# A change to a kernel

A Trainium2 kernel in Tile for eight cores. Each change is traced through the code before it is run; then its result is given, and at the end why.

## The inputs

From the reference program:

~~~python
D_MODEL = 2048
BATCH = 1
SEQ = 256
DEPTH = 1
CHUNK = 64
D_BRANCH = D_MODEL // 2
HEAD_DIM = 64
RWKV_HEADS = D_BRANCH // HEAD_DIM
ATTN_HEADS = D_BRANCH // HEAD_DIM
LORA_DECAY = 64
LORA_ICLR = 64
DECAY_SCALE = 0.606531
PAST_CHUNKS = 8
PAST = PAST_CHUNKS * CHUNK
BAND = (PAST_CHUNKS + 1) * CHUNK
REL_CLIP = 256
N_BRANCH = 2
NORM_EPS = 1e-6
GN_EPS = 64e-5
IN_SIZES = (D_BRANCH,) * 8 + (D_MODEL,) * 2
D_IN = sum(IN_SIZES)
kernel_name = "hybrid_rwkv7_chunkattn_gated_block"
_first_inputs = setup_float32
_narrow_inputs = setup_float32
~~~

The reference program's inputs, by name, type and shape, before any split over the cores:

~~~text
x: bfloat16 [1, 256, 2048]
pre_norm_g: bfloat16 [1, 2048]
post_norm_g: bfloat16 [1, 2048]
w_in: bfloat16 [1, 2048, 12288]
mu_rkv: bfloat16 [1, 3, 1024]
mu_wa: bfloat16 [1, 2, 2048]
w0: bfloat16 [1, 1024]
w1: bfloat16 [1, 2048, 64]
w2: bfloat16 [1, 64, 1024]
a0: bfloat16 [1, 1024]
a1: bfloat16 [1, 2048, 64]
a2: bfloat16 [1, 64, 1024]
k_k: bfloat16 [1, 1024]
k_a: bfloat16 [1, 1024]
r_k: bfloat16 [1, 16, 64]
ln_x_g: bfloat16 [1, 1024]
ln_x_b: bfloat16 [1, 1024]
rel_bias: bfloat16 [1, 16, 513]
w_branch_rwkv: bfloat16 [1, 1024, 2048]
w_branch_attn: bfloat16 [1, 1024, 2048]
b_merge: bfloat16 [1, 2, 2048]
w_out: bfloat16 [1, 2048, 2048]
~~~

## The kernel

This version passes the check below.

~~~python
from concourse import mybir
import concourse.bass as bass
BF = mybir.dt.bfloat16
F = mybir.dt.float32
A = mybir.AluOpType
AF = mybir.ActivationFunctionType
X = mybir.AxisListType.X
GROUPS = [list(range(8))]
DECAY = 0.606531
def input_shard_spec():
    a = ("core_a", "core_b", "hbm")
    return {
        "mu_rkv": (None, None, a),
        "w0": (None, a), "a0": (None, a), "k_k": (None, a), "k_a": (None, a),
        "ln_x_g": (None, a), "ln_x_b": (None, a),
        "w2": (None, None, a), "a2": (None, None, a),
        "r_k": (None, a, None), "rel_bias": (None, a, None),
        "w_branch_rwkv": (None, None, a), "w_branch_attn": (None, None, a),
        "b_merge": (None, None, a), "w_out": (None, None, a),
        "post_norm_g": (None, a),
    }
def kernel(tc, ins, outs):
    with tc.sbuf_pool(name="sb", bufs=1) as sb, tc.psum_pool(name="ps", bufs=1) as pp:
        with tc.manual_schedule(engines={mybir.EngineType.PE}):
            _body(tc, ins, outs, sb, pp)
def _body(tc, ins, outs, sb, pp):
    nc = tc.nc
    V, S, P, PE = nc.vector, nc.scalar, nc.gpsimd, nc.tensor
    out = outs[0]
    TAGS = {"w_r": "wr", "evr0": "wr", "w_k": "wk", "eva": "wk",
            "w_qa": "wqa", "evo0": "wqa", "w_ka": "wka", "evo1": "wka"}
    def T(shape, dt, name):
        return sb.tile(shape, dt, name=name, tag=TAGS.get(name, name))
    BUFS = {"c": 2, "pj": 2, "at": 2, "inv": 2}
    def PS(tag, dt=F):
        return pp.tile([128, 512 if dt == F else 1024], dt, name=tag, tag=tag, bufs=BUFS[tag])
    def mm(o, l, r, start=True, stop=True, **k):
        PE.matmul(o, l, r, start=start, stop=stop, **k)
    gm = T([12, 512], BF, "gm")
    nc.scalar.dma_start(out=gm[0:4, :], in_=ins["pre_norm_g"][0].rearrange("(q c) -> q c", q=4))
    nc.scalar.dma_start(out=gm[4:12, :], in_=ins["mu_wa"][0].rearrange("b (q c) -> (b q) c", q=4))
    xv = ins["x"][0].rearrange("(t p) d -> p t d", p=128)
    xq = [T([128, 2, 512], BF, f"x{q}") for q in range(4)]
    w1a1 = T([128, 2, 16, 64], BF, "w1a1")
    def load_x(q):
        nc.sync.dma_start(out=xq[q][:], in_=xv[:, :, 512 * q:512 * q + 512])
    load_x(0)
    for b, n in enumerate(("w1", "a1")):
        nc.sync.dma_start(out=w1a1[:, b].rearrange("p (q i) c -> p q i c", q=4),
                          in_=ins[n][0].rearrange("(q p i) c -> p q i c", q=4, p=128))
    for q in (1, 2, 3):
        load_x(q)
    pid = nc.sync.partition_id()
    rows = T([32, 128], BF, "rows")
    w2a2 = T([128, 128], BF, "w2a2")
    tiny = [(w2a2[0:64, :], ins["w2"][0]), (w2a2[64:128, :], ins["a2"][0]), (rows[0:3, :], ins["mu_rkv"][0])]
    late = []
    for i, n in enumerate(["w0", "a0", "k_k", "k_a", "ln_x_g", "ln_x_b"]):
        (tiny if i < 3 else late).append((rows[3 + i:4 + i, :], ins[n][:, :]))
    late.append((rows[9:10, :], ins["r_k"].rearrange("o h n -> o (h n)")))
    late.append((rows[10:14, :], ins["b_merge"][0].rearrange("b (t p) -> (b t) p", p=128)))
    wv = ins["w_in"][0].rearrange("(q p i) c -> p q i c", q=4, p=128)
    wg = {}
    def load_w(name, j):
        wg[name] = T([128, 16, 128], BF, "w_" + name)
        for q in range(4):
            nc.sync.dma_start(out=wg[name][:, 4 * q:4 * q + 4], in_=wv[:, q, :, bass.ds(pid * 128 + j * 1024, 128)])
            if late and q % 2:
                for _ in range(2 if len(late) > 1 else 1):
                    o, i = late.pop(0)
                    nc.sync.dma_start(out=o, in_=i)
    load_w("k", 1)
    load_w("v", 2)
    load_w("r", 0)
    load_w("qa", 4)
    load_w("ka", 5)
    load_w("zr", 3)
    wb = {}
    def load_m(n, j):
        wg[n] = T([128, 16, 256], BF, "w_" + n)
        for q in range(4):
            nc.sync.dma_start(out=wg[n][:, 4 * q:4 * q + 4], in_=wv[:, q, :, bass.ds(pid * 256 + 8192 + j * 2048, 256)])
    def load_b(n, key):
        wb[n] = T([128, 8, 256], BF, "wb_" + n)
        nc.sync.dma_start(out=wb[n][:], in_=ins[key][0].rearrange("(r p) c -> p r c", p=128))
    bw = T([128, 2, 384], BF, "bw")
    rb = ins["rel_bias"]
    for h in range(2):
        rbv = rb[0, h:h + 1, 1:2]
        nc.sync.dma_start(out=bw[:, h, :], in_=bass.AP(rbv.tensor, rbv.offset, [[1, 128], [1, 384]]))
    load_w("va", 6)
    load_w("za", 7)
    load_m("ma", 1)
    load_b("a", "w_branch_attn")
    load_m("mr", 0)
    load_b("r", "w_branch_rwkv")
    wo = T([128, 16, 256], BF, "wo")
    nc.sync.dma_start(out=wo[:], in_=ins["w_out"][0].rearrange("(k p) c -> p k c", p=128))
    gpb = T([128, 256], BF, "gpb")
    gpv = ins["post_norm_g"]
    nc.sync.dma_start(out=gpb[:], in_=gpv[0:1, :].to_broadcast([128, 256]))
    ones = T([128, 128], BF, "ones")
    ident = T([128, 128], BF, "ident")
    V.memset(ones[:], 1.0)
    P.affine_select(ident[:], ones[:], [[-1, 128]], A.is_equal, 0.0, base=0, channel_multiplier=1)
    I32 = mybir.dt.int32
    ti, si, xi = (T([128, 64], I32, n) for n in ("ti", "si", "xi"))
    P.iota(ti[:], [[1, 64]], base=0, channel_multiplier=0)
    P.iota(si[:], [[0, 64]], base=0, channel_multiplier=1)
    V.tensor_scalar(si[:], si[:], 63, None, A.bitwise_and)
    V.tensor_tensor(xi[:], ti[:], si[:], A.bitwise_xor)
    tf, sf, xf = (T([128, 64], F, n) for n in ("tf", "sf", "xf"))
    for o_, i_ in ((tf, ti), (sf, si), (xf, xi)):
        V.tensor_copy(o_[:], i_[:])
    mskT = T([128, 2, 64], BF, "mskT")
    V.tensor_tensor(mskT[:, 0, :], tf[:], sf[:], A.is_gt)
    V.tensor_tensor(mskT[:, 1, :], tf[:], sf[:], A.is_ge)
    V.tensor_tensor(xf[:], xf[:], mskT[:, 0, :], A.mult)
    for o, i in tiny:
        P.dma_start(out=o, in_=i)
    onesb = T([128, 512], BF, "onesb")
    V.memset(onesb[:], 1.0)
    onesf = T([128, 128], F, "onesf")
    V.memset(onesf[:], 1.0)
    identf = T([128, 128], F, "identf")
    V.tensor_copy(identf[:], ident[:])
    neghalf = T([128, 2], F, "neghalf")
    V.memset(neghalf[:], -0.5)
    bones = T([128, 128], BF, "bones")
    V.memset(bones[:], 0.0)
    V.memset(bones[0:64, 0:64], 1.0)
    V.memset(bones[64:128, 64:128], 1.0)
    hsel = T([128, 2], BF, "hsel")
    V.memset(hsel[:], 0.0)
    V.memset(hsel[0:64, 0:1], 1.0)
    V.memset(hsel[64:128, 1:2], 1.0)
    zeros = T([128, 128], BF, "zeros")
    V.memset(zeros[:], 0.0)
    cmat = T([128, 128], BF, "cmat")
    V.scalar_tensor_tensor(cmat[:], bones[:], -1.0 / 64, ident[:], A.mult, A.add)
    identc2 = T([128, 2, 64], BF, "identc2")
    for i in range(2):
        V.tensor_tensor(identc2[:, i], ident[:, 0:64], ident[:, 64:128], A.add)
    lev = [1, 2, 4, 8, 16, 32]
    lm = {}
    rst = T([128, 4, 65], F, "rst")
    V.memset(rst[:], 1.0)
    V.memset(rst[:, :, 0:1], 0.0)
    hT = T([128, 16, 256], BF, "hT")
    g32 = T([128, 4, 4], F, "g32")
    muwa = T([128, 2, 4, 4], BF, "muwa")
    ssq = T([128, 2, 4], F, "ssq")
    junk = T([128, 512], BF, "junk")
    junka = T([128, 512], BF, "junka")
    wd = T([128, 2, 16, 64], BF, "wd")
    lba = T([128, 257], BF, "lba")
    V.memset(lba[:, 0:1], 0.0)
    E = mybir.EngineType
    warm = T([128, 2], BF, "warm")
    S.activation(warm[:], ones[:, 0:2], AF.Tanh)
    with tc.manual_schedule(engines={E.PE, E.Activation, E.DVE}):
        wps = PS("pj")
        for _ in range(6):
            mm(wps[:, 0:512], ones[:], onesb[:])
        gps = PS("c", BF)
        gpv = gps[:, 0:48].rearrange("p (i n) -> p i n", i=4)
        for i in range(4):
            PE.transpose(gpv[:, i, :], gm[0:12, i::4], ident[0:12, 0:12])
        V.tensor_copy(g32[:], gpv[:, :, 0:4].rearrange("p i q -> p q i"))
        V.tensor_copy(muwa[:], gpv[:, :, 4:12].rearrange("p i (b q) -> p b q i", b=2))
        mu16 = muwa[:].rearrange("p b q i -> p b (q i)")
        def turn(q):
            tps = PS("c", BF), PS("at", BF)
            for i in range(4):
                tpv = tps[i // 2][:, 0:512].rearrange("p (k t) -> p k t", k=2)
                for j in range(2):
                    PE.transpose(tpv[:, i % 2, 128 * j:128 * j + 128], xq[q][:, j, i::4], ident[:])
            return [t[:, 0:512].rearrange("p (k t) -> p k t", k=2) for t in tps]
        def turn_s(q, tp):
            for i in range(2):
                S.activation(hT[:, 4 * q + i, :], tp[0][:, i, :], AF.Copy, scale=g32[:, q, i:i + 1])
        def turn_v(q, tp):
            V.tensor_tensor(hT[:, 4 * q + 2:4 * q + 4, :], tp[1], g32[:, q, 2:4].unsqueeze(2).to_broadcast([128, 2, 256]), A.mult)
        def stat(e, q, j):
            xs_ = xq[q][:, j, :]
            if e is S:
                S.activation(junka[:], xs_, AF.Square, accum_out=ssq[:, j, q:q + 1])
            else:
                V.scalar_tensor_tensor(junk[:], xs_, 1.0, xs_, A.mult, A.mult, accum_out=ssq[:, j, q:q + 1])
        lp1, lp0 = PS("inv"), PS("inv")
        def lora(l, w, q):
            for k in range(4 * q, 4 * q + 4):
                for b in range(2):
                    mm(l[64 * b:64 * b + 64, 0:256], w[:, b, k, :], hT[:, k, :], start=(k == 0), stop=(k == 15))
        def warm_up(n):
            for _ in range(n):
                mm(wps[:, 0:512], ones[:], onesb[:])
        t0 = turn(0)
        warm_up(2)
        stat(S, 0, 0)
        turn_s(0, t0)
        V.tensor_tensor(wd[:, 0], w1a1[:, 0], mu16[:, 0].unsqueeze(2).to_broadcast([128, 16, 64]), A.mult)
        P.tensor_tensor(wd[:, 1], w1a1[:, 1], mu16[:, 1].unsqueeze(2).to_broadcast([128, 16, 64]), A.mult)
        turn_v(0, t0)
        t1 = turn(1)
        stat(S, 0, 1)
        turn_s(1, t1)
        turn_v(1, t1)
        stat(V, 1, 0)
        stat(V, 1, 1)
        lora(lp0, w1a1, 0)
        t2 = turn(2)
        turn_s(2, t2)
        turn_v(2, t2)
        lora(lp1, wd, 0)
        t3 = turn(3)
        turn_s(3, t3)
        turn_v(3, t3)
        stat(V, 2, 0)
        stat(S, 2, 1)
        stat(V, 3, 0)
        stat(S, 3, 1)
        lora(lp0, w1a1, 1)
        lora(lp1, wd, 1)
        for q in (2, 3):
            lora(lp0, w1a1, q)
            lora(lp1, wd, q)
        rstd = T([128, 2], F, "rstd")
        V.tensor_reduce(rstd[:], ssq[:], X, A.add)
        V.tensor_scalar(rstd[:], rstd[:], 1.0 / 2048, 1e-6, A.mult, A.add)
        P.tensor_tensor(rstd[:], rstd[:], neghalf[:], A.pow)
        dg = T([128, 2, 128], F, "dg")
        for j in range(2):
            V.tensor_scalar(dg[:, j, :], identf[:], rstd[:, j:j + 1], None, A.mult)
    cb = {}
    for b in lev:
        cb[b] = T([128, 64], BF, f"cb{b}")
        P.tensor_scalar(cb[b][:], xf[:], float(b), None, A.is_ge)
    for b in lev:
        if b == 32:
            lm[b] = cb[b]
        else:
            lm[b] = T([128, 64], BF, f"lm{b}")
            P.tensor_tensor(lm[b][:], cb[b][:], cb[2 * b][:], A.subtract)
    rbc = T([128, 256], F, "rbc")
    def rbc_matmul():
        rps = PS("c")
        mm(rps[:, 0:256], onesf[:], dg[:].rearrange("p a b -> p (a b)"))
        S.activation(rbc[:], rps[:, 0:256], AF.Copy)
    queue = []
    def fill(n):
        while n > 0 and queue:
            try:
                n -= next(queue[0])
            except StopIteration:
                queue.pop(0)
    held = []
    def flush():
        while held:
            held.pop(0)()
    def drain():
        fill(1 << 20)
    def gproj(w, done, hold=False):
        ps = PS("pj")
        for k_ in range(16):
            mm(ps[:, 0:256], w[:, k_, :], hT[:, k_, :], start=(k_ == 0), stop=(k_ == 15))
            if k_ < 15:
                yield 1
        if hold:
            held.append(lambda: done(ps))
        else:
            done(ps)
        yield 1
    raws, shf = {}, {}
    for n in "kvr":
        raws[n] = T([128, 257], F, "raw_" + n)
        V.memset(raws[n][:, 0:1], 0.0)
    def raw(n, ps):
        idx = "rkv".index(n)
        V.tensor_tensor(raws[n][:, 1:257], ps[:, 0:256], rbc[:], A.mult)
        tmp = T([128, 256], F, "tmp_" + n)
        S.activation(tmp[:], raws[n][:, 1:257], AF.Copy, scale=vec2[:, idx:idx + 1])
        return tmp
    def mix(n, tmp):
        idx = "rkv".index(n)
        shf[n] = T([128, 256], BF, "t_" + n)
        V.scalar_tensor_tensor(shf[n][:], raws[n][:, 0:256], MU(idx), tmp[:], A.mult, A.add)
    def shifted(n):
        return gproj(wg[n], lambda ps: mix(n, raw(n, ps)), hold=True)
    pk = PS("pj")
    for k_ in range(8):
        mm(pk[:, 0:256], wg["k"][:, k_, :], hT[:, k_, :], start=(k_ == 0), stop=False)
    vps = PS("at", BF)
    PE.transpose(vps[:, 0:14], rows[0:14, :], ident[0:14, 0:14])
    vec = T([128, 14], F, "vec")
    V.tensor_copy(vec[:], vps[:, 0:14])
    MU = lambda i: vec[:, i:i + 1]
    KK, KA, LG, LB = vec[:, 5:6], vec[:, 6:7], vec[:, 7:8], vec[:, 8:9]
    vec2 = T([128, 10], F, "vec2")
    V.tensor_scalar(vec2[:, 0:3], vec[:, 0:3], -1.0, 1.0, A.mult, A.add)
    V.tensor_scalar(vec2[:, 3:5], vec[:, 3:5], 0.5, None, A.mult)
    V.tensor_scalar(vec2[:, 5:6], KA, 0.5, None, A.mult)
    V.tensor_scalar(vec2[:, 6:7], KA, -0.5, 1.0, A.mult, A.add)
    bmh = T([128, 4], F, "bmh")
    V.tensor_scalar(bmh[:], vec[:, 10:14], 0.5, None, A.mult)
    rkones = T([128, 128], BF, "rkones")
    V.tensor_scalar(rkones[:], bones[:], vec[:, 9:10], None, A.mult)
    qT, kT = T([128, 256], BF, "qT"), T([128, 256], BF, "kT")
    va = T([128, 2, 128], BF, "va")
    ready = set()
    def need(n):
        while n not in ready:
            fill(1)
    def done_q(ps):
        V.scalar_tensor_tensor(qT[:], ps[:, 0:256], 0.125, rbc[:], A.mult, A.mult)
    def done_k(ps):
        V.tensor_tensor(kT[:], ps[:, 0:256], rbc[:], A.mult)
        ready.add("ka")
    def gva():
        for j in range(2):
            ps = PS("pj")
            for kb in range(16):
                mm(ps[:, 0:128], hT[:, kb, 128 * j:128 * j + 128], wg["va"][:, kb, :], start=(kb == 0), stop=(kb == 15))
                if kb < 15:
                    yield 0.5
            S.activation(va[:, j, :], ps[:, 0:128], AF.Copy, scale=rstd[:, j:j + 1])
            if j:
                ready.add("va")
            yield 0.5
    sil = {}
    def gsilu(n):
        def done(ps):
            zs = T([128, 256], F, "zs_" + n)
            V.tensor_tensor(zs[:], ps[:, 0:256], rbc[:], A.mult)
            th = T([128, 256], F, "th_" + n)
            S.activation(th[:], zs[:], AF.Tanh, scale=0.5)
            sil[n] = T([128, 256], F, "sl_" + n)
            V.scalar_tensor_tensor(sil[n][:], th[:], 1.0, zs[:], A.add, A.mult)
        return gproj(wg[n], done)
    tg = {n: T([128, 2, 256], F, "tg" + n) for n in ("ma", "mr")}
    hg = T([128, 2, 256], F, "hg")
    def ggate(n, j):
        bi, js = (0 if n == "mr" else 1), slice(128 * j, 128 * j + 128)
        ps = PS("pj")
        pv = ps[:, 0:256].rearrange("p (c t) -> p c t", c=2)
        for ct in range(2):
            for k_ in range(16):
                mm(pv[:, ct, :], wg[n][:, k_, 128 * ct:128 * ct + 128], hT[:, k_, js], start=(k_ == 0), stop=(k_ == 15))
                if (ct, k_) != (1, 15):
                    yield 0.5
        g = T([128, 2, 128], F, f"g{n}{j}")
        V.tensor_tensor(g[:], pv, rbc[:, js].unsqueeze(1).to_broadcast([128, 2, 128]), A.mult)
        for ct in range(2):
            S.activation(tg[n][:, ct, js], g[:, ct], AF.Tanh, scale=0.5, bias=bmh[:, 2 * bi + ct:2 * bi + ct + 1])
        if n == "mr":
            V.tensor_scalar(hg[:, :, js], tg[n][:, :, js], 0.5, 0.5, A.mult, A.add)
        yield 0.5
    queue += [shifted("v"), shifted("r"), gproj(wg["qa"], done_q), gproj(wg["ka"], done_k), gsilu("zr"), gva(),
              gsilu("za"), ggate("ma", 0), ggate("ma", 1), ggate("mr", 0), ggate("mr", 1)]
    HF = [slice(0, 64), slice(64, 128)]
    def prod(l, i, tag="c"):
        pvs = []
        for h in range(2):
            ps = PS(tag)
            pv = ps[:, 0:128].rearrange("p (j t) -> p j t", j=2)
            for j in range(2):
                for f in range(2):
                    cs = slice(128 * j + 64 * f, 128 * j + 64 * f + 64)
                    mm(pv[HF[f], j, :], l[HF[h], cs], AR[HF[h], i, cs])
            pvs.append(pv)
        return pvs
    def evac(j, o, i):
        if j:
            S.activation(o, i, AF.Copy)
        else:
            V.tensor_copy(o, i)
    with tc.manual_schedule(engines={E.PE, E.Activation, E.DVE}):
        rbc_matmul()
        for k_ in range(8, 16):
            mm(pk[:, 0:256], wg["k"][:, k_, :], hT[:, k_, :], start=False, stop=(k_ == 15))
        lt = T([128, 256], BF, "lt")
        V.tensor_tensor(lba[:, 1:257], lp1[:, 0:256], rbc[:], A.mult)
        V.tensor_tensor(lt[:], lp0[:, 0:256], rbc[:], A.mult)
        V.tensor_tensor(lt[:], lt[:], lba[:, 0:256], A.add)
        V.tensor_tensor(raws["k"][:, 1:257], pk[:, 0:256], rbc[:], A.mult)
        V.tensor_tensor(lt[:], lt[:], lba[:, 1:257], A.subtract)
        lsb = T([64, 256], BF, "lsb")
        S.activation(lsb[:], lt[0:64, :], AF.Tanh)
        l2 = PS("c"), PS("c")
        fill(8)
        mm(l2[0][:, 0:256], w2a2[0:64, :], lsb[:])
        mm(l2[1][:, 0:256], w2a2[64:128, :], lt[64:128, :])
        tw = T([128, 256], F, "tw")
        ta = T([128, 256], BF, "ta")
        S.activation(tw[:], l2[0][:, 0:256], AF.Tanh, scale=0.5, bias=vec2[:, 3:4])
        tmp_k = T([128, 256], F, "tmp_k")
        S.activation(tmp_k[:], raws["k"][:, 1:257], AF.Copy, scale=vec2[:, 1:2])
        S.activation(ta[:], l2[1][:, 0:256], AF.Tanh, scale=0.5, bias=vec2[:, 4:5])
        kkr, kf, k2, bb = (T([128, 256], BF, n) for n in ("kkr", "kf", "k2", "bb"))
        lw = T([128, 4, 65], F, "lw")
        V.memset(lw[:, :, 0:1], 0.0)
        V.tensor_scalar(lw[:, :, 1:65], tw[:].rearrange("p (c t) -> p c t", t=64), -DECAY / 2, -DECAY / 2, A.mult, A.add)
        L5 = T([128, 4, 65], F, "L5")
        fl = lambda t: t.rearrange("p c t -> p (c t)")
        V.tensor_tensor_scan(fl(L5[:]), fl(rst[:]), fl(lw[:]), 0.0, A.mult, A.add)
        mix("k", tmp_k)
        k = shf["k"]
        V.tensor_scalar(kkr[:], k[:], KK, None, A.mult)
        fill(11)
        c4 = lambda t: t.rearrange("p (c t) -> p c t", t=64)
        eP, eI, eV = (T([128, 256], BF, n) for n in ("eP", "eI", "eV"))
        PC = T([128, 4], F, "PC")
        S.activation(c4(eI[:]), L5[:, :, 1:65], AF.Exp, scale=-1.0)
        S.activation(c4(eV[:]), L5[:, :, 0:64], AF.Exp)
        sq = T([128, 256], BF, "sq")
        S.activation(sq[:], k[:], AF.Square, scale=KK)
        V.scalar_tensor_tensor(bb[:], ta[:], 1.0, kkr[:], A.add, A.mult)
        AR = T([128, 2, 256], BF, "AR")
        bt, kt, be, ke, rk = (T([128, 256], BF, n) for n in ("bt", "kt", "be", "ke", "rk"))
        V.tensor_tensor(AR[:, 0, :], kkr[:], eV[:], A.mult)
        V.tensor_tensor(bt[:], bb[:], eI[:], A.mult)
        fill(5)
        sps = PS("at")
        for j in range(2):
            mm(sps[:, 2 * j:2 * j + 2], sq[:, 128 * j:128 * j + 128], hsel[:])
        nn = T([128, 4], F, "nn")
        V.tensor_scalar(nn[:], sps[:, 0:4], 1e-24, -2.0, A.max, A.mult)
        V.reciprocal(nn[:], nn[:])
        fill(3)
        pvs = prod(bt, 0)
        LabT = T([128, 2, 2, 64], BF, "LabT")
        for j in range(2):
            for h in range(2):
                n1 = nn[:, 2 * j + h:2 * j + h + 1]
                if h:
                    S.activation(LabT[:, j, h, :], pvs[h][:, j, :], AF.Copy, scale=n1)
                else:
                    V.tensor_scalar(LabT[:, j, h, :], pvs[h][:, j, :], n1, None, A.mult)
        LT = {}
        lab4 = LabT[:].rearrange("p j h t -> p (j h) t")
        TT1 = T([128, 2, 2, 64], BF, "TT1")
        for b in lev:
            LT[b] = T([128, 2, 2, 64], BF, f"LT{b}")
        L4 = lambda b: LT[b][:].rearrange("p j h t -> p (j h) t")
        lmb = lambda b: lm[b][:].unsqueeze(1).to_broadcast([128, 4, 64])
        V.tensor_tensor(L4(1), lab4, lmb(1), A.mult)
        V.tensor_tensor(L4(2), lab4, lmb(2), A.mult)
        V.tensor_tensor(TT1[:].rearrange("p j h t -> p j (h t)"), LT[1][:].rearrange("p j h t -> p j (h t)"),
                        identc2[:].rearrange("p h t -> p (h t)").unsqueeze(1).to_broadcast([128, 2, 128]), A.add)
        for b in lev[2:]:
            P.tensor_tensor(L4(b), lab4, lmb(b), A.mult)
        def eye():
            xp = PS("inv"), PS("inv")
            for j in range(2):
                mm(xp[j][:, 0:128], ident[:], identc2[:].rearrange("p h t -> p (h t)"), stop=False)
            return xp
        h2 = lambda t: t.rearrange("p (h t) -> p h t", h=2)
        Tc, TTc = {}, {}
        xp = eye()
        fill(8)
        for j in range(2):
            for h in range(2):
                for f in range(2):
                    mm(xp[j][HF[f], 64 * h:64 * h + 64], LT[1][HF[f], j, h, :], identc2[HF[f], 0, :], start=False, stop=(h == 1))
            Tc[j] = T([128, 2, 64], BF, f"T1_{j}")
            evac(j, Tc[j][:], h2(xp[j][:, 0:128]))
            TTc[j] = TT1[:, j]
    S.activation(PC[:], L5[:, :, 64], AF.Exp)
    S.activation(c4(eP[:]), L5[:, :, 1:65], AF.Exp)
    flush()
    V.tensor_scalar(kf[:], ta[:], vec2[:, 5:6], vec2[:, 6:7], A.mult, A.add)
    V.tensor_tensor(k2[:], k[:], kf[:], A.mult)
    V.tensor_tensor(kt[:], k2[:], eI[:], A.mult)
    pcb = PC[:].unsqueeze(2).to_broadcast([128, 4, 64])
    P.tensor_tensor(c4(be[:]), c4(bt[:]), pcb, A.mult)
    P.tensor_tensor(c4(ke[:]), c4(kt[:]), pcb, A.mult)
    dps = {}
    for c in (1, 2):
        dps[c] = T([128, 128], BF, f"dp{c}")
        P.tensor_scalar(dps[c][:], ident[:], PC[:, c:c + 1], None, A.mult)
    Wm, Bn, Kn, Vn = {}, {}, {}, {}
    LakT, LrbT, LrkT = (T([128, 2, 2, 64], BF, n) for n in ("LakT", "LrbT", "LrkT"))
    ms = lambda i: mskT[:, i, :].unsqueeze(1).to_broadcast([128, 2, 64])
    def side_lak():
        pvs = prod(kt, 0)
        for h in range(2):
            V.tensor_tensor(LakT[:, :, h, :], pvs[h], ms(0), A.mult)
    def side_nat(j):
        while "v" not in shf:
            fill(1)
        v = shf["v"]
        js = slice(128 * j, 128 * j + 128)
        tp = PS("c")
        mm(tp[:, 0:128], v[:, js], cmat[:])
        mm(tp[:, 128:256], AR[:, 0, js], ident[:])
        mm(tp[:, 256:384], ke[:, js], ident[:])
        mm(tp[:, 384:512], be[:, js], ident[:])
        W = T([128, 2, 128], BF, f"W{j}")
        kv = T([128, 2, 128], BF, f"kvn{j}")
        S.activation(kv[:, 1, :], tp[:, 0:128], AF.Copy)
        S.activation(W[:, :, 0:64], tp[:, 128:256].rearrange("p (h d) -> p h d", h=2), AF.Copy)
        S.activation(kv[:, 0, :], tp[:, 256:384], AF.Copy)
        bn = T([128, 2, 64], BF, f"bn{j}")
        for h in range(2):
            S.activation(bn[:, h, :], tp[:, 384 + 64 * h:448 + 64 * h], AF.Copy, scale=nn[:, 2 * j + h:2 * j + h + 1])
        Kn[j], Vn[j] = kv[:, 0, :], kv[:, 1, :]
        Bn[j] = bn[:].rearrange("p h d -> p (h d)")
        Wm[j] = W
    def side_lv():
        for j in range(2):
            lv = PS("c")
            for h in range(2):
                for f in range(2):
                    mm(lv[HF[f], 64 * h:64 * h + 64], LakT[HF[f], j, h, :], Vn[j][HF[f], HF[h]])
            evac(j, Wm[j][:, :, 64:128], lv[:, 0:128].rearrange("p (h d) -> p h d", h=2))
    def side_r():
        while "r" not in shf:
            fill(1)
        V.tensor_tensor(AR[:, 1, :], shf["r"][:], eP[:], A.mult)
        P.tensor_tensor(rk[:], shf["r"][:], k2[:], A.mult)
    def side_lrb():
        pvs = prod(bt, 1)
        for j in range(2):
            for h in range(2):
                V.scalar_tensor_tensor(LrbT[:, j, h, :], pvs[h][:, j, :], nn[:, 2 * j + h:2 * j + h + 1], mskT[:, 1, :], A.mult, A.mult)
    def side_lrk():
        pvs = prod(kt, 1)
        for h in range(2):
            V.tensor_tensor(LrkT[:, :, h, :], pvs[h], ms(1), A.mult)
    bv = T([128, 256], F, "bv")
    def side_bonus():
        bps = PS("at")
        mm(bps[:, 0:256], rkones[:], rk[:])
        V.tensor_tensor(bv[:], bps[:, 0:256], shf["v"][:], A.mult)
    gap = {(4, 0): (side_lak, 1), (8, 0): (lambda: side_nat(0), 0), (16, 0): (lambda: side_nat(1), 0), (16, 1): (side_lv, 1),
           (8, 1): (side_r, 2), (32, 0): (side_lrb, 1), (32, 1): (side_lrk, 1)}
    def between(b, i):
        f, n = gap.get((b, i), (None, 2))
        if f:
            f()
        fill(n)
    for b in lev[1:]:
        last = b == lev[-1]
        xs = {}
        xp = eye()
        for j in range(2):
            for h in range(2):
                for f in range(2):
                    mm(xp[j][HF[f], 64 * h:64 * h + 64], LT[b][HF[f], j, h, :], Tc[j][HF[f], h, :], start=False, stop=(h == 1))
            xs[j] = T([128, 2, 64], BF, f"X{b}_{j}")
            evac(j, xs[j][:], h2(xp[j][:, 0:128]))
        between(b, 0)
        for j in range(2):
            tps = PS("inv")
            if not last:
                for h in range(2):
                    for f in range(2):
                        mm(tps[HF[f], 64 * h:64 * h + 64], TTc[j][HF[f], h, :], xs[j][HF[f], h, :])
            for h in range(2):
                for f in range(2):
                    mm(tps[HF[f], 128 + 64 * h:192 + 64 * h], xs[j][HF[f], h, :], TTc[j][HF[f], h, :])
            if not last:
                Tc[j] = T([128, 2, 64], BF, f"Tn{b}_{j}")
                evac(j, Tc[j][:], h2(tps[:, 0:128]))
            tt = T([128, 2, 64], BF, f"TTn{b}_{j}")
            evac(j, tt[:], h2(tps[:, 128:256]))
            TTc[j] = tt[:]
        between(b, 1)
    PT = T([128, 2, 2, 256], BF, "PT")
    bias, prb = {}, {}
    for h in range(2):
        for j in range(2):
            n = 128 * (j + 1)
            bt_ = T([128, n], BF, f"bias{h}{j}")
            hi = 255 + 128 * j
            P.tensor_copy(bt_[:], bw[:, h, hi - n + 1:hi + 1][:, ::-1])
            P.memset(bt_[0:64, n - 64:n], -1e30)
            bias[h, j] = bt_
    def score(h, j):
        hs, n = HF[h], 128 * (j + 1)
        sp = PS("c")
        mm(sp[:, 0:n], ident[:], bias[h, j][:], stop=False)
        mm(sp[:, 0:n], qT[hs, 128 * j:128 * j + 128], kT[hs, 0:n], start=False)
        mx = T([128, 1], F, f"mx{h}{j}")
        V.tensor_reduce(mx[:], sp[:, 0:n], X, A.max, negate=True)
        pr = T([128, n], BF, f"pr{h}{j}")
        rsum = T([128, 1], F, f"rsum{h}{j}")
        S.activation(pr[:], sp[:, 0:n], AF.Exp, bias=mx[:], accum_out=rsum[:])
        V.reciprocal(rsum[:], rsum[:])
        pn = T([128, n], BF, f"pn{h}{j}")
        V.tensor_scalar(pn[:], pr[:], rsum[:], None, A.mult)
        prb[h, j] = pn
    def flip(h, j):
        n = 128 * (j + 1)
        tp = PS("inv", BF)
        for kt_ in range(j + 1):
            PE.transpose(tp[:, 128 * kt_:128 * kt_ + 128], prb[h, j][:, 128 * kt_:128 * kt_ + 128], ident[:])
        evac(j, PT[:, h, 0:j + 1, 128 * j:128 * j + 128], tp[:, 0:n].rearrange("p (k q) -> p k q", q=128))
    fill(3)
    G, H, ZT = {}, {}, {}
    flat = lambda t: t.rearrange("p h d -> p (h d)")
    for j in range(2):
        ps = PS("inv")
        for h in range(2):
            for f in range(2):
                mm(ps[HF[f], 128 * h:128 * h + 128], TTc[j][HF[f], h, :], Wm[j][HF[f], h, :])
        gh = T([128, 2, 2, 64], BF, f"GH{j}")
        evac(j, gh[:].rearrange("p a h d -> p h a d"), ps[:, 0:256].rearrange("p (h a d) -> p h a d", h=2, a=2))
        G[j], H[j] = gh[:, 0], gh[:, 1]
    side_bonus()
    fill(1)
    MT, St, sps_ = {}, {}, {}
    MTv = {}
    def m_t(c):
        j, rs = c // 2, HF[c % 2]
        ps = PS("inv")
        mm(ps[:, 0:128], ident[:], dps[c][:], stop=False)
        mm(ps[:, 0:128], flat(G[j][rs]), Bn[j][rs], start=False)
        MT[c] = T([128, 128], BF, f"MT{c}")
        V.tensor_tensor(MT[c][:], ps[:, 0:128], bones[:], A.mult)
    def s_local(c):
        j, rs = c // 2, HF[c % 2]
        sps_[c] = PS("at" if c == 0 else "c")
        mm(sps_[c][:, 0:128], Bn[j][rs], flat(H[j][rs]), stop=False)
        mm(sps_[c][:, 0:128], Kn[j][rs], Vn[j][rs], start=False, stop=(c == 0))
    def s_step(c):
        if c > 0:
            mm(sps_[c][:, 0:128], MT[c][:], St[c][:], start=False)
        St[c + 1] = T([128, 128], BF, f"St{c + 1}")
        V.tensor_tensor(St[c + 1][:], sps_[c][:, 0:128], bones[:], A.mult)
    def z_t(c):
        j, f = c // 2, c % 2
        ZT[c] = T([128, 64], BF, f"ZT{c}")
        zp = PS("inv")
        mm(zp[:, 0:64], ident[:], AR[:, 1, 64 * c:64 * c + 64], stop=False)
        for h in range(2):
            mm(zp[HF[h], 0:64], G[j][HF[f], h, :], LrbT[HF[f], j, h, :], start=False, stop=True)
        S.activation(ZT[c][:], zp[:, 0:64], AF.Copy)
    yps = {}
    def y_local(j):
        yps[j] = PS("at")
        mm(yps[j][:, 0:128], zeros[:], ident[:], stop=False)
        for f in range(2):
            for h in range(2):
                o = yps[j][HF[f], HF[h]]
                mm(o, LrkT[HF[f], j, h, :], Vn[j][HF[f], HF[h]], start=False, stop=False)
                mm(o, LrbT[HF[f], j, h, :], H[j][HF[f], h, :], start=False, stop=(j == 0 and f == 0 and h == 1))
    def y_state(c):
        mm(yps[c // 2][HF[c % 2], 0:128], ZT[c][:], St[c][:], start=False)
    yns, evrs, gb = {}, {}, {}
    def norm(j):
        gss = T([128, 2], F, f"gss{j}")
        ysq = T([128, 2, 64], BF, f"ysq{j}")
        for h in range(2):
            S.activation(ysq[:, h, :], yps[j][:, HF[h]], AF.Square, scale=0.125, accum_out=gss[:, h:h + 1])
        V.tensor_scalar(gss[:], gss[:], 64e-5, None, A.add)
        P.tensor_tensor(gss[:], gss[:], neghalf[:], A.pow)
        yns[j] = T([128, 128], BF, f"yn{j}")
        for h in range(2):
            V.tensor_scalar(yns[j][:, HF[h]], yps[j][:, HF[h]], gss[:, h:h + 1], None, A.mult)
    def gates():
        while "zr" not in sil:
            fill(1)
        zr = sil["zr"]
        gs = T([128, 256], F, "gs")
        V.scalar_tensor_tensor(bv[:], bv[:], LB, zr[:], A.add, A.mult)
        V.tensor_scalar(gs[:], zr[:], LG, None, A.mult)
        gb["gs"] = gs
    def y_out(j):
        js = slice(128 * j, 128 * j + 128)
        ytp = PS("inv", BF)
        PE.transpose(ytp[:, 0:128], yns[j][:], ident[:])
        t1 = T([128, 128], F, f"t1{j}")
        V.tensor_tensor(t1[:], ytp[:, 0:128], gb["gs"][:, js], A.mult)
        yr = T([128, 128], BF, f"yr{j}")
        V.tensor_tensor(yr[:], t1[:], bv[:, js], A.add)
        evrs[j] = T([128, 8, 128], BF, f"evr{j}")
        _bcast(tc, evrs[j], yr[:], "R p t -> S p R t", f"r{j}")
    s_local(0)
    s_step(0)
    m_t(1)
    s_local(1)
    fill(1)
    z_t(1)
    m_t(2)
    s_local(2)
    fill(1)
    s_step(1)
    y_local(0)
    y_state(1)
    norm(0)
    z_t(2)
    z_t(3)
    s_step(2)
    y_local(1)
    y_state(2)
    fill(2)
    y_state(3)
    norm(1)
    need("ka")
    gates()
    score(0, 0)
    score(0, 1)
    fill(2)
    y_out(0)
    fill(6)
    y_out(1)
    flip(0, 0)
    flip(0, 1)
    score(1, 0)
    score(1, 1)
    while "za" not in sil:
        fill(1)
    fill(6)
    flip(1, 0)
    flip(1, 1)
    need("va")
    fill(4)
    za = sil["za"]
    op_ = PS("at")
    for h in range(2):
        hs = HF[h]
        mm(op_[hs, 0:256], va[:, 0, hs], PT[:, h, 0, :], stop=False)
        mm(op_[hs, 128:256], va[:, 1, hs], PT[:, h, 1, 128:256], start=False)
    ya = T([128, 256], BF, "ya")
    V.scalar_tensor_tensor(ya[:], op_[:, 0:256], 0.5, za[:], A.mult, A.mult)
    eva = T([128, 8, 256], BF, "eva")
    _bcast(tc, eva, ya[:], "R p t -> S p R t", "a")
    ua = T([128, 2, 256], F, "ua")
    evms = {}
    def branch(n, ev, j):
        ps = PS("c")
        pv = ps[:, 0:256].rearrange("p (c t) -> p c t", c=2)
        for ct in range(2):
            for R in range(8):
                mm(pv[:, ct, :], wb[n][:, R, 128 * ct:128 * ct + 128], ev[:, R, :], start=(R == 0), stop=(R == 7))
        return pv
    for j in range(2):
        js = slice(128 * j, 128 * j + 128)
        drain()
        V.scalar_tensor_tensor(ua[:, :, js], tg["ma"][:, :, js], 1.0, branch("a", eva[:, :, js], j), A.add, A.mult)
        ur = T([128, 2, 128], F, f"ur{j}")
        V.tensor_tensor(ur[:], branch("r", evrs[j], j), hg[:, :, js], A.mult)
        mg = T([128, 2, 128], BF, f"mg{j}")
        V.tensor_tensor(mg[:], ur[:], ua[:, :, js], A.add)
        evms[j] = T([128, 8, 2, 128], BF, f"evm{j}")
        _bcast(tc, evms[j], mg[:], "R p c t -> S p R c t", f"m{j}")
    for j in range(2):
        evm = evms[j]
        wps = PS("c")
        for _ in range(6):
            mm(wps[:, 0:256], ones[:], onesb[:, 0:256])
        om = T([128, 258], BF, f"om{j}")
        ps = PS("at")
        for q in range(16):
            mm(ps[:, 0:256], evm[:, q // 2, q % 2, :], wo[:, q, :], start=(q == 0), stop=(q == 15))
        jk = T([128, 256], BF, f"jk{j}")
        sc = T([128, 1], F, f"sc{j}")
        S.activation(jk[:], ps[:, 0:256], AF.Square, scale=0.5, accum_out=sc[:])
        V.scalar_tensor_tensor(om[:, 0:256], ps[:, 0:256], 0.5, gpb[:], A.mult, A.mult)
        V.tensor_copy(om[:, 256:257], sc[:])
        V.tensor_tensor(om[:, 257:258], sc[:], om[:, 256:257], A.subtract)
        evo = T([128, 8, 258], BF, f"evo{j}")
        _bcast(tc, evo, om[:], "R p c -> S p R c", f"o{j}")
        tot = T([128, 1], F, f"tot{j}")
        V.tensor_reduce(tot[:], evo[:, :, 256:258], mybir.AxisListType.XY, A.add)
        V.tensor_scalar(tot[:], tot[:], 1.0 / 2048, 1e-6, A.mult, A.add)
        P.tensor_tensor(tot[:], tot[:], neghalf[:, 0:1], A.pow)
        for q in range(4):
            res = T([128, 2, 256], BF, f"res{j}{q}")
            if q % 2 == 0:
                V.tensor_scalar(res[:], evo[:, 2 * q:2 * q + 2, 0:256], tot[:], None, A.mult)
            else:
                S.activation(res[:], evo[:, 2 * q:2 * q + 2, 0:256], AF.Copy, scale=tot[:])
            fr = res[:].rearrange("p r c -> p (r c)")
            V.tensor_tensor(fr, fr, xq[q][:, j, :], A.add)
            (nc.sync if q % 2 == 0 else nc.scalar).dma_start(out=out[0, 128 * j:128 * j + 128, 512 * q:512 * q + 512], in_=fr)
def _bcast(tc, dst, src, pat, stream):
    with tc.collective(replica_groups=GROUPS, shared_outs=[dst[:]], sems=1, stream=stream) as cc:
        (s,) = cc.sems
        inc = cc.remote_dma_broadcast_einops(dst[:], src, remote_sem=s, repeat=pat)
        cc.wait_inc(s, inc, acquire=[dst[:]])
~~~

## The check

Each version is built for the chip and then run in the instruction-level simulator with its race detector on. The run must end, and the outputs must be finite and agree with the reference within bounds. A version can fail by a data race, a semaphore race, a deadlock, NaN or inf, wrong values, a read of memory that it has not written, or a refusal by the build. The simulator fills memory that was never written with NaN and refuses most reads of bytes that still belong to an earlier tile. Tile gives a tile its slot at its first write; tiles of one tag take their slots in the order in which the code first writes them, while other ready work may be reordered; a deadlock over slots is found when the kernel is built.

## Change 1, to the kernel above

~~~diff
--- before.py
+++ after.py
@@ -31,7 +31,7 @@
             "w_qa": "wqa", "evo0": "wqa", "w_ka": "wka", "evo1": "wka"}
     def T(shape, dt, name):
         return sb.tile(shape, dt, name=name, tag=TAGS.get(name, name))
-    BUFS = {"c": 2, "pj": 2, "at": 2, "inv": 2}
+    BUFS = {"c": 2, "pj": 2, "at": 1, "sc": 1, "inv": 2}
     def PS(tag, dt=F):
         return pp.tile([128, 512 if dt == F else 1024], dt, name=tag, tag=tag, bufs=BUFS[tag])
     def mm(o, l, r, start=True, stop=True, **k):
@@ -170,7 +170,7 @@
         V.tensor_copy(muwa[:], gpv[:, :, 4:12].rearrange("p i (b q) -> p b q i", b=2))
         mu16 = muwa[:].rearrange("p b q i -> p b (q i)")
         def turn(q):
-            tps = PS("c", BF), PS("at", BF)
+            tps = PS("c", BF), PS("sc" if q % 2 else "at", BF)
             for i in range(4):
                 tpv = tps[i // 2][:, 0:512].rearrange("p (k t) -> p k t", k=2)
                 for j in range(2):
@@ -290,7 +290,7 @@
     pk = PS("pj")
     for k_ in range(8):
         mm(pk[:, 0:256], wg["k"][:, k_, :], hT[:, k_, :], start=(k_ == 0), stop=False)
-    vps = PS("at", BF)
+    vps = PS("sc", BF)
     PE.transpose(vps[:, 0:14], rows[0:14, :], ident[0:14, 0:14])
     vec = T([128, 14], F, "vec")
     V.tensor_copy(vec[:], vps[:, 0:14])
@@ -447,8 +447,7 @@
         V.tensor_tensor(L4(2), lab4, lmb(2), A.mult)
         V.tensor_tensor(TT1[:].rearrange("p j h t -> p j (h t)"), LT[1][:].rearrange("p j h t -> p j (h t)"),
                         identc2[:].rearrange("p h t -> p (h t)").unsqueeze(1).to_broadcast([128, 2, 128]), A.add)
-        for b in lev[2:]:
-            P.tensor_tensor(L4(b), lab4, lmb(b), A.mult)
+        P.tensor_tensor(L4(4), lab4, lmb(4), A.mult)
         def eye():
             xp = PS("inv"), PS("inv")
             for j in range(2):
@@ -456,8 +455,10 @@
             return xp
         h2 = lambda t: t.rearrange("p (h t) -> p h t", h=2)
         Tc, TTc = {}, {}
+        W = T([128, 2, 2, 128], BF, "W")
+        Vn, Kn, Bn = (T([128, 2, 128], BF, n) for n in ("Vn", "Kn", "Bn"))
         xp = eye()
-        fill(8)
+        fill(9)
         for j in range(2):
             for h in range(2):
                 for f in range(2):
@@ -473,49 +474,50 @@
     V.tensor_tensor(kt[:], k2[:], eI[:], A.mult)
     pcb = PC[:].unsqueeze(2).to_broadcast([128, 4, 64])
     P.tensor_tensor(c4(be[:]), c4(bt[:]), pcb, A.mult)
+    P.tensor_tensor(L4(8), lab4, lmb(8), A.mult)
     P.tensor_tensor(c4(ke[:]), c4(kt[:]), pcb, A.mult)
+    for b in (16, 32):
+        P.tensor_tensor(L4(b), lab4, lmb(b), A.mult)
     dps = {}
     for c in (1, 2):
         dps[c] = T([128, 128], BF, f"dp{c}")
         P.tensor_scalar(dps[c][:], ident[:], PC[:, c:c + 1], None, A.mult)
-    Wm, Bn, Kn, Vn = {}, {}, {}, {}
     LakT, LrbT, LrkT = (T([128, 2, 2, 64], BF, n) for n in ("LakT", "LrbT", "LrkT"))
     ms = lambda i: mskT[:, i, :].unsqueeze(1).to_broadcast([128, 2, 64])
+    def side_nat_a():
+        v = shf["v"]
+        tp = PS("c")
+        for j in range(2):
+            js = slice(128 * j, 128 * j + 128)
+            mm(tp[:, 128 * j:128 * j + 128], v[:, js], cmat[:])
+            mm(tp[:, 256 + 128 * j:384 + 128 * j], AR[:, 0, js], ident[:])
+        S.activation(Vn[:].rearrange("p j d -> p (j d)"), tp[:, 0:256], AF.Copy)
+        S.activation(W[:, :, :, 0:64], tp[:, 256:512].rearrange("p (j h d) -> p j h d", j=2, h=2), AF.Copy)
+    def side_nat_b():
+        tp = PS("c")
+        for j in range(2):
+            js = slice(128 * j, 128 * j + 128)
+            mm(tp[:, 128 * j:128 * j + 128], ke[:, js], ident[:])
+            mm(tp[:, 256 + 128 * j:384 + 128 * j], be[:, js], ident[:])
+        S.activation(Kn[:].rearrange("p j d -> p (j d)"), tp[:, 0:256], AF.Copy)
+        for j in range(2):
+            for h in range(2):
+                S.activation(Bn[:, j, HF[h]], tp[:, 256 + 128 * j + 64 * h:320 + 128 * j + 64 * h], AF.Copy, scale=nn[:, 2 * j + h:2 * j + h + 1])
     def side_lak():
         pvs = prod(kt, 0)
         for h in range(2):
             V.tensor_tensor(LakT[:, :, h, :], pvs[h], ms(0), A.mult)
-    def side_nat(j):
-        while "v" not in shf:
-            fill(1)
-        v = shf["v"]
-        js = slice(128 * j, 128 * j + 128)
-        tp = PS("c")
-        mm(tp[:, 0:128], v[:, js], cmat[:])
-        mm(tp[:, 128:256], AR[:, 0, js], ident[:])
-        mm(tp[:, 256:384], ke[:, js], ident[:])
-        mm(tp[:, 384:512], be[:, js], ident[:])
-        W = T([128, 2, 128], BF, f"W{j}")
-        kv = T([128, 2, 128], BF, f"kvn{j}")
-        S.activation(kv[:, 1, :], tp[:, 0:128], AF.Copy)
-        S.activation(W[:, :, 0:64], tp[:, 128:256].rearrange("p (h d) -> p h d", h=2), AF.Copy)
-        S.activation(kv[:, 0, :], tp[:, 256:384], AF.Copy)
-        bn = T([128, 2, 64], BF, f"bn{j}")
-        for h in range(2):
-            S.activation(bn[:, h, :], tp[:, 384 + 64 * h:448 + 64 * h], AF.Copy, scale=nn[:, 2 * j + h:2 * j + h + 1])
-        Kn[j], Vn[j] = kv[:, 0, :], kv[:, 1, :]
-        Bn[j] = bn[:].rearrange("p h d -> p (h d)")
-        Wm[j] = W
     def side_lv():
-        for j in range(2):
-            lv = PS("c")
+        lv = PS("c")
+        for j in range(2):
             for h in range(2):
                 for f in range(2):
-                    mm(lv[HF[f], 64 * h:64 * h + 64], LakT[HF[f], j, h, :], Vn[j][HF[f], HF[h]])
-            evac(j, Wm[j][:, :, 64:128], lv[:, 0:128].rearrange("p (h d) -> p h d", h=2))
+                    mm(lv[HF[f], 128 * j + 64 * h:128 * j + 64 * h + 64], LakT[HF[f], j, h, :], Vn[HF[f], j, HF[h]])
+        S.activation(W[:, :, :, 64:128], lv[:, 0:256].rearrange("p (j h d) -> p j h d", j=2, h=2), AF.Copy)
     def side_r():
         while "r" not in shf:
             fill(1)
+        flush()
         V.tensor_tensor(AR[:, 1, :], shf["r"][:], eP[:], A.mult)
         P.tensor_tensor(rk[:], shf["r"][:], k2[:], A.mult)
     def side_lrb():
@@ -532,8 +534,8 @@
         bps = PS("at")
         mm(bps[:, 0:256], rkones[:], rk[:])
         V.tensor_tensor(bv[:], bps[:, 0:256], shf["v"][:], A.mult)
-    gap = {(4, 0): (side_lak, 1), (8, 0): (lambda: side_nat(0), 0), (16, 0): (lambda: side_nat(1), 0), (16, 1): (side_lv, 1),
-           (8, 1): (side_r, 2), (32, 0): (side_lrb, 1), (32, 1): (side_lrk, 1)}
+    gap = {(2, 0): (side_nat_a, 1), (2, 1): (side_r, 4), (4, 0): (side_lak, 1), (4, 1): (None, 4), (8, 0): (side_nat_b, 1), (8, 1): (side_lv, 2),
+           (16, 0): (side_lrb, 1), (16, 1): (side_lrk, 2), (32, 0): (side_bonus, 2), (32, 1): (None, 4)}
     def between(b, i):
         f, n = gap.get((b, i), (None, 2))
         if f:
@@ -578,7 +580,7 @@
             bias[h, j] = bt_
     def score(h, j):
         hs, n = HF[h], 128 * (j + 1)
-        sp = PS("c")
+        sp = PS("sc")
         mm(sp[:, 0:n], ident[:], bias[h, j][:], stop=False)
         mm(sp[:, 0:n], qT[hs, 128 * j:128 * j + 128], kT[hs, 0:n], start=False)
         mx = T([128, 1], F, f"mx{h}{j}")
@@ -596,38 +598,36 @@
         for kt_ in range(j + 1):
             PE.transpose(tp[:, 128 * kt_:128 * kt_ + 128], prb[h, j][:, 128 * kt_:128 * kt_ + 128], ident[:])
         evac(j, PT[:, h, 0:j + 1, 128 * j:128 * j + 128], tp[:, 0:n].rearrange("p (k q) -> p k q", q=128))
-    fill(3)
     G, H, ZT = {}, {}, {}
     flat = lambda t: t.rearrange("p h d -> p (h d)")
     for j in range(2):
         ps = PS("inv")
         for h in range(2):
             for f in range(2):
-                mm(ps[HF[f], 128 * h:128 * h + 128], TTc[j][HF[f], h, :], Wm[j][HF[f], h, :])
+                mm(ps[HF[f], 128 * h:128 * h + 128], TTc[j][HF[f], h, :], W[HF[f], j, h, :])
         gh = T([128, 2, 2, 64], BF, f"GH{j}")
         evac(j, gh[:].rearrange("p a h d -> p h a d"), ps[:, 0:256].rearrange("p (h a d) -> p h a d", h=2, a=2))
         G[j], H[j] = gh[:, 0], gh[:, 1]
-    side_bonus()
-    fill(1)
-    MT, St, sps_ = {}, {}, {}
-    MTv = {}
+    MT, St = {}, {}
+    sps_ = PS("c")
     def m_t(c):
         j, rs = c // 2, HF[c % 2]
         ps = PS("inv")
         mm(ps[:, 0:128], ident[:], dps[c][:], stop=False)
-        mm(ps[:, 0:128], flat(G[j][rs]), Bn[j][rs], start=False)
+        mm(ps[:, 0:128], flat(G[j][rs]), Bn[rs, j, :], start=False)
         MT[c] = T([128, 128], BF, f"MT{c}")
         V.tensor_tensor(MT[c][:], ps[:, 0:128], bones[:], A.mult)
     def s_local(c):
         j, rs = c // 2, HF[c % 2]
-        sps_[c] = PS("at" if c == 0 else "c")
-        mm(sps_[c][:, 0:128], Bn[j][rs], flat(H[j][rs]), stop=False)
-        mm(sps_[c][:, 0:128], Kn[j][rs], Vn[j][rs], start=False, stop=(c == 0))
+        o = sps_[:, 128 * c:128 * c + 128]
+        mm(o, Bn[rs, j, :], flat(H[j][rs]), stop=False)
+        mm(o, Kn[rs, j, :], Vn[rs, j, :], start=False, stop=(c == 0))
     def s_step(c):
+        o = sps_[:, 128 * c:128 * c + 128]
         if c > 0:
-            mm(sps_[c][:, 0:128], MT[c][:], St[c][:], start=False)
+            mm(o, MT[c][:], St[c][:], start=False)
         St[c + 1] = T([128, 128], BF, f"St{c + 1}")
-        V.tensor_tensor(St[c + 1][:], sps_[c][:, 0:128], bones[:], A.mult)
+        V.tensor_tensor(St[c + 1][:], o, bones[:], A.mult)
     def z_t(c):
         j, f = c // 2, c % 2
         ZT[c] = T([128, 64], BF, f"ZT{c}")
@@ -636,14 +636,14 @@
         for h in range(2):
             mm(zp[HF[h], 0:64], G[j][HF[f], h, :], LrbT[HF[f], j, h, :], start=False, stop=True)
         S.activation(ZT[c][:], zp[:, 0:64], AF.Copy)
-    yps = {}
+    yp_ = PS("at")
+    yps = {j: yp_[:, 128 * j:128 * j + 128] for j in range(2)}
     def y_local(j):
-        yps[j] = PS("at")
         mm(yps[j][:, 0:128], zeros[:], ident[:], stop=False)
         for f in range(2):
             for h in range(2):
                 o = yps[j][HF[f], HF[h]]
-                mm(o, LrkT[HF[f], j, h, :], Vn[j][HF[f], HF[h]], start=False, stop=False)
+                mm(o, LrkT[HF[f], j, h, :], Vn[HF[f], j, HF[h]], start=False, stop=False)
                 mm(o, LrbT[HF[f], j, h, :], H[j][HF[f], h, :], start=False, stop=(j == 0 and f == 0 and h == 1))
     def y_state(c):
         mm(yps[c // 2][HF[c % 2], 0:128], ZT[c][:], St[c][:], start=False)
@@ -676,48 +676,48 @@
         V.tensor_tensor(yr[:], t1[:], bv[:, js], A.add)
         evrs[j] = T([128, 8, 128], BF, f"evr{j}")
         _bcast(tc, evrs[j], yr[:], "R p t -> S p R t", f"r{j}")
+    fill(3)
     s_local(0)
     s_step(0)
     m_t(1)
     s_local(1)
-    fill(1)
+    score(0, 0)
     z_t(1)
     m_t(2)
     s_local(2)
-    fill(1)
+    fill(2)
     s_step(1)
     y_local(0)
     y_state(1)
     norm(0)
     z_t(2)
     z_t(3)
+    score(0, 1)
     s_step(2)
     y_local(1)
     y_state(2)
     fill(2)
     y_state(3)
     norm(1)
-    need("ka")
     gates()
-    score(0, 0)
-    score(0, 1)
-    fill(2)
+    flip(0, 0)
+    score(1, 0)
+    fill(4)
     y_out(0)
-    fill(6)
+    flip(0, 1)
+    score(1, 1)
+    fill(4)
     y_out(1)
-    flip(0, 0)
-    flip(0, 1)
-    score(1, 0)
-    score(1, 1)
+    fill(3)
+    flip(1, 0)
+    fill(3)
+    flip(1, 1)
+    need("va")
     while "za" not in sil:
         fill(1)
-    fill(6)
-    flip(1, 0)
-    flip(1, 1)
-    need("va")
     fill(4)
     za = sil["za"]
-    op_ = PS("at")
+    op_ = PS("sc")
     for h in range(2):
         hs = HF[h]
         mm(op_[hs, 0:256], va[:, 0, hs], PT[:, h, 0, :], stop=False)
@@ -751,7 +751,7 @@
         for _ in range(6):
             mm(wps[:, 0:256], ones[:], onesb[:, 0:256])
         om = T([128, 258], BF, f"om{j}")
-        ps = PS("at")
+        ps = PS("sc" if j else "at")
         for q in range(16):
             mm(ps[:, 0:256], evm[:, q // 2, q % 2, :], wo[:, q, :], start=(q == 0), stop=(q == 15))
         jk = T([128, 256], BF, f"jk{j}")
~~~

### Trace

1. The hunks in order.
   - BUFS: "at" goes from 2 to 1, "sc" 1 is new. Banks: c 2 + pj 2 + at 1 + sc 1 + inv 2 = 8.
   - `turn`: second tile is "at" for q 0 and 2, "sc" for q 1 and 3.
   - `vps`: "at" to "sc".
   - LT masks: only L4(4) stays in the manual block; L4(8), 16 and 32 move after `be` and `ke` on GpSimd.
   - New joint tiles W, Vn, Kn, Bn; `fill(8)` becomes `fill(9)`.
   - `side_nat(j)` becomes `side_nat_a` and `side_nat_b`; `side_lv` uses one "c" tile; `side_r` gains `flush()`.
   - `gap` is rewritten, with `side_bonus` in (32, 0).
   - `score` uses "sc"; `fill(3)`, `side_bonus()` and `fill(1)` leave their old places.
   - `sps_` is one "c" bank with columns 128c for c = 0, 1, 2; `yps` is one "at" bank with two column halves.
   - Tail: `fill(3)` before `s_local(0)`, scores moved earlier, `need("ka")` removed, flips spread out.
   - `op_` goes to "sc"; the last projection uses "at" for j = 0 and "sc" for j = 1.

2. PSUM size: each tile is 512 fp32 or 1024 bf16, which is 2 KiB, one bank. The Trainium skill's PSUM page gives 8 banks per partition, and the total is 8. It fits exactly.

3. Can the one-slot tags block? "at" in order: turn 0, turn 2, `sps`, `bps`, `yp_`, the projection of j = 0. "sc": turn 1, turn 3, `vps`, four scores, `op_`, the projection of j = 1. Turn 2 is written after `turn_v(0, t0)` is emitted, turn 3 after `turn_v(1, t1)`. `sps` follows turn 2's reader; `bps` follows the `nn` reduction of `sps`. `yp_` follows the `bv` product. Each reader is emitted before the next tile's first write, so no cycle appears here.

4. "c": `prod` takes two tiles and reads them; `side_nat_a`, `side_nat_b` and `side_lv` take one each. `sps_` holds one slot to `s_step(2)`; scores no longer use "c", and no other "c" tile is opened until `branch`. It closes.

5. SBUF: W is 2·2·128·2 = 1024 bytes, as W0 + W1 were. Vn + Kn + Bn are 3·512 = 1536; kvn0, kvn1, bn0 and bn1 were 512 + 512 + 256 + 256 = 1536. No growth.

6. Writers of the new tiles: Vn and the first 64 columns of W come from `side_nat_a` at (2, 0), Kn and Bn from `side_nat_b` at (8, 0), the rest of W from `side_lv` at (8, 1). LakT comes at (4, 0), before `side_lv`. W is read only after the loop. The PSUM reads are on ScalarE, which may read PSUM. L4(8) is emitted after the block and before its first use at b = 8. All are written before their readers.

7. `side_nat_a` reads `shf["v"]` with no loop around it. Is it set? A `gproj` yields 15 times and once more after the last matmul, 16 units. In the block the fills are 8 + 11 + 5 + 3 + 9 = 36. v ends at 16 and r at 32, both in `held`; `flush()` after the block runs both. So `shf["v"]` and `shf["r"]` exist, and 4 matmuls of qa are done. It closes.

8. The qa matmuls in that fill need the "pj" slot that v's PSUM holds until `flush()`. The passing version had 35 units there and so 3 qa matmuls in the same position; the fourth adds no new wait, as the slot is already taken by the first. Nothing changes.

9. `need("ka")` is gone. Is kT written when `score(0, 0)` reads it? The writer is `V.tensor_tensor(kT[:], ps[:, 0:256], rbc[:], A.mult)` in `done_k`, run in the 16th step of ka. In the queue v, r, qa, ka take units 1-16, 17-32, 33-48, 49-64. So kT is written at unit 64, qT at unit 48.
   - After the block: 36.
   - (2, 0) 1 → 37; (2, 1) 4 → 41; (4, 0) 1 → 42; (4, 1) 4 → 46.
   - (8, 0) 1 → 47; (8, 1) 2 → 49; (16, 0) 1 → 50; (16, 1) 2 → 52.
   - (32, 0) 2 → 54; (32, 1) 4 → 58.
   - `fill(3)` before `s_local(0)` → 61.

   Then `s_local(0)`, `s_step(0)`, `m_t(1)`, `s_local(1)` call no fill, and `score(0, 0)` follows.

10. Does anything else advance the queue in between? `side_r` has `while "r" not in shf: fill(1)`, but r is already there; its `flush()` finds `held` empty. StopIteration takes no unit. `need` is called only with "va", later. So at `score(0, 0)` the ka generator has issued 13 of 16 matmuls and `done_k` has not run.

11. What is read: `mm(sp[:, 0:n], qT[hs, 128 * j:128 * j + 128], kT[hs, 0:n], start=False)` with h = 0, j = 0 reads kT[0:64, 0:128]. qT was written at unit 48. kT has no write at all before this line, and a tile gets its slot at its first write. No reordering can help: the read precedes the write in the trace, so a later `done_k` would be ordered behind it, not ahead. The next fill, `fill(2)` after `s_local(2)`, reaches only 63. This is a read of memory never written, certain on every schedule.

12. `score(0, 1)` comes after units 61 + 2 = 63, again before 64, so it also reads an unwritten kT.

13. `sps_` in one bank: the order is `s_local(1)`, `score(0, 0)`, `z_t(1)`, `m_t(2)`, `s_local(2)`, `s_step(1)`. `s_local(2)` begins with `mm(o, Bn[rs, j, :], flat(H[j][rs]), stop=False)`, start True. The skill's PSUM page says such a matmul clears the written-bits over the whole 2 KiB bank in the quadrants it writes, here all 128 partitions. The group of columns 128-255 is still open, so `mm(o, MT[c][:], St[c][:], start=False)` for c = 1 overwrites its local part instead of adding. St[2] loses that part. This is a second fault. For c = 2 no start follows, so its written-bits are not cleared.

14. `yps` in one bank: `y_local(1)` starts after `y_state(1)`, the last accumulation into half 0, so the cleared bits do not matter there. `norm(0)` reads data, not bits. `gates()` has its own loop on "zr", and "va" and "za" are waited for. Those close.

15. Ranking: the read of kT at `score(0, 0)` is certain and comes before `s_step(1)`, where the overwritten partial sum would bite. An unwritten tile may show at the build or in the simulator, but the cause is the same. The forecast is a read of never-written memory, with wrong values behind it.

Verdict before the run: it reads memory that it has not written, or goes out of bounds (chance of passing: 3 in 100).

### Result

The version read memory that it had not written, or went out of bounds.

~~~text
concourse.bass_interp.WorkerFailure: Worker process crashed during simulation: 1 (exit code 1), 2 (exit code 1), 3 (exit code 1), 4 (exit code 1), 5 (exit code 1), 6 (exit code 1), 7 (exit code 1), 8 (exit code 1)
Worker 1 raised RuntimeError: Attempt to read data for sbuf tensor kT_456 (id: 79) accessed memory that's uninitialized
(The other workers' errors are in this exception's `raised`, and on stderr.)
~~~

## Trying a fix

Step 11 found it: kT_456 is the tile kT, unwritten at unit 61 when score(0, 0) reads it; worker 1's message shows the cores' common fault. The removed need("ka") must precede that score. Step 13's overwritten partial sum needs s_step(1) before s_local(2).

~~~diff
--- before.py
+++ after.py
@@ -682,10 +682,11 @@
     m_t(1)
     s_local(1)
+    need("ka")
     score(0, 0)
     z_t(1)
     m_t(2)
-    s_local(2)
     fill(2)
     s_step(1)
+    s_local(2)
     y_local(0)
     y_state(1)
~~~

need("ka") advances the queue from 61 to 64, so done_k writes kT before either score that first reads it. Column group 1 of sps_ is then finished and read before s_local(2) clears the bank's bits, and group 2 closes in s_step(2). No tile or bank is added. The two `fill(2)` calls before `gates()` start three units further on, and `s_local(2)` waits for the read of St[2]'s sum; neither makes a visible cycle. A hidden slot or value fault remains the risk. Chance of passing: 87 in 100.

The patched version passed the check.

The pass confirms that `need("ka")` supplies the missing write, so the patch cures the fault; it was not run on a chip. No run tested the move of `s_local(2)` alone, so no run bears out step 13. `s_local(2)` now comes after `s_step(1)`; a second bank for the sum of c = 2 would also keep its start away from the open sum of c = 1. The printed text is worker 1's alone: for the others only the crash is shown.

## Why change 1 failed

The rule is the check's own: a matmul's read of bytes never written is refused, and a producer emitted later in the program cannot be ordered ahead of its reader. Before the change, `need("ka")` stood ahead of the first score and ran the queue until `done_k` had been issued, whatever the fill counts came to.

A chip would be harmed too: nothing orders a write of the keys before this matmul, so the scores would be formed from whatever the bytes held (not run).

The trace in hindsight. The forecast was right. Steps 9 to 11 decided it, and step 12 holds as well. Step 1 has a slip: `L4(8)` is issued between `be` and `ke`, not after both. `L4(4)` is the only mask product of the shortened loop left in the block; `L4(1)` and `L4(2)` also stand there, on VectorE. Nothing in the forecast rests on it.

The first result does not settle step 13, since that run stopped at `score(0, 0)`, before `s_local(2)`. The PSUM page supports that step. The patched version finishes the sum of c = 1 and reads it before `s_local(2)` clears the bank's written-bits, but its pass does not show what the old order would have given.

To carry over. When a change moves a consumer earlier among code emitted piecemeal by counted `fill` calls, changes those counts, or drops a `need`, recount the units issued before the consumer against the unit at which its producer writes. Where a `need` for that producer still stands ahead of the consumer, the counts do not matter for this.
